# Expert-output combine before the second layer norm: the first gate weighting moved from the Vector engine to the Scalar engine, with a new `weighted` semaphore

A Trainium2 kernel in raw Bass, reviewed for correctness before it was run.

## The reference

~~~python
import math
import jax
import jax.numpy as jnp
from jax import lax
import numpy as np
D_MODEL = 1024
BATCH = 1
SEQ = 256
DEPTH = 2
GRID_W = 64
CTX_LEN = 256
F_GROUPS = 4
F_DIM = 64
F_WIDTH = F_GROUPS * F_DIM
A_HEADS = 4
A_DH = 64
A_DV = 2 * A_DH
A_QK_WIDTH = A_HEADS * 2 * A_DH
A_WIDTH = A_HEADS * A_DV
Q_BLOCK = 128
ROPE_BASE = 10000.0
G_GROUPS = 4
G_DIM = 64
G_WIDTH = G_GROUPS * G_DIM
CHUNK = 128
MIX_WIDTH = F_WIDTH + A_WIDTH + G_WIDTH
IN_COLS = F_WIDTH + 2 * A_QK_WIDTH + A_WIDTH + 2 * G_WIDTH
COL_SPLITS = [F_WIDTH, F_WIDTH + A_QK_WIDTH, F_WIDTH + 2 * A_QK_WIDTH, F_WIDTH + 2 * A_QK_WIDTH + A_WIDTH]
N_EXPERTS = 16
N_EXPERT_GROUPS = 4
EXPERTS_PER_GROUP = N_EXPERTS // N_EXPERT_GROUPS
TOP_K = 2
D_EXPERT = 512
LN_EPS = 1e-5
RMS_EPS = 1e-5
DEEPNORM_ALPHA = (2 * DEPTH) ** 0.25
DEEPNORM_BETA = (8 * DEPTH) ** -0.25
kernel_name = "hybrid_fourier_diffattn_sgu_moe_dit"
def _layernorm(x, g, b):
    xf = x.astype(jnp.float32)
    mu = jnp.mean(xf, axis=-1, keepdims=True)
    var = jnp.mean(jnp.square(xf - mu), axis=-1, keepdims=True)
    return ((xf - mu) * lax.rsqrt(var + LN_EPS) * g + b).astype(x.dtype)
def _modulate(h, shift, scale):
    return h * (1 + scale) + shift
def _axial_rope_tables(n):
    rows = n // GRID_W
    row = jnp.repeat(jnp.arange(rows, dtype=jnp.float32), GRID_W)
    col = jnp.tile(jnp.arange(GRID_W, dtype=jnp.float32), rows)
    half = A_DH // 2
    inv = ROPE_BASE ** (-jnp.arange(0, half, 2, dtype=jnp.float32) / half)
    ang = jnp.stack([row[:, None] * inv, col[:, None] * inv], axis=1)
    return jnp.cos(ang), jnp.sin(ang)
def _apply_axial_rope(t, cos, sin):
    shp = t.shape
    tr = t.reshape(shp[:-1] + (2, 2, A_DH // 4))
    t1, t2 = tr[..., 0, :], tr[..., 1, :]
    cs, sn = cos[:, None, None], sin[:, None, None]
    out = jnp.stack([t1 * cs - t2 * sn, t1 * sn + t2 * cs], axis=-2)
    return out.reshape(shp).astype(t.dtype)
def _split_groups(p):
    b, n, _ = p.shape
    f, q, k, v, g = jnp.split(p, COL_SPLITS, axis=-1)
    q = q.reshape(b, n, A_HEADS, 2, A_DH)
    k = k.reshape(b, n, A_HEADS, 2, A_DH)
    v = v.reshape(b, n, A_HEADS, A_DV)
    return f, q, k, v, g
def _fourier_mix(f, w):
    b, n, _ = f.shape
    fg = f.reshape(b, n, F_GROUPS, F_DIM).astype(jnp.float32)
    spec = jnp.fft.fftn(fg, axes=(1, 3), norm="ortho").real
    y = jnp.einsum('bngc,gcd->bngd', spec, w.astype(jnp.float32))
    return y.reshape(b, n, F_WIDTH).astype(f.dtype)
def _diff_attn_block(q, k, v, lam):
    s = jnp.einsum('bhcqd,bhckd->bhcqk', q, k).astype(jnp.float32) * (A_DH ** -0.5)
    p = jax.nn.softmax(s, axis=-1)
    a = p[:, :, 0] - lam * p[:, :, 1]
    return jnp.einsum('bhqk,bhkd->bhqd', a.astype(v.dtype), v)
def _latent_diff_attn(q, k_all, v_all, lam):
    b, h, _, n, dh = q.shape
    nb = n // Q_BLOCK
    qb = q.reshape(b, h, 2, nb, Q_BLOCK, dh).transpose(3, 0, 1, 2, 4, 5)
    out = lax.map(lambda qi: _diff_attn_block(qi, k_all, v_all, lam), qb)
    return out.transpose(1, 2, 0, 3, 4).reshape(b, h, n, A_DV)
def _diff_head_norm(o, gain, lam_init):
    of = o.astype(jnp.float32)
    of = of * lax.rsqrt(jnp.mean(of * of, axis=-1, keepdims=True) + RMS_EPS) * gain * (1 - lam_init)
    b, h, n, dv = o.shape
    return of.transpose(0, 2, 1, 3).reshape(b, n, h * dv).astype(o.dtype)
def _to_heads(q, k, v):
    return q.transpose(0, 2, 3, 1, 4), k.transpose(0, 2, 3, 1, 4), v.transpose(0, 2, 1, 3)
def _chunk_sgu(g, ln_g, ln_b, w_s, b_s):
    b, n, _ = g.shape
    g = jax.nn.gelu(g)
    u, v = jnp.split(g, 2, axis=-1)
    v = _layernorm(v, ln_g, ln_b)
    vc = v.reshape(b, n // CHUNK, CHUNK, G_GROUPS, G_DIM)
    mixed = jnp.einsum('bcpgd,gqp->bcqgd', vc, w_s) + jnp.swapaxes(b_s, 0, 1)[:, :, None]
    return u * mixed.reshape(b, n, G_WIDTH)
def _route(h, w_router, router_bias):
    b, t, _ = h.shape
    scores = jax.nn.sigmoid(jnp.einsum('btd,de->bte', h, w_router).astype(jnp.float32))
    sel = scores + router_bias.astype(jnp.float32)
    group_score = jnp.sum(lax.top_k(sel.reshape(b, t, N_EXPERT_GROUPS, EXPERTS_PER_GROUP), TOP_K)[0], axis=-1)
    gidx = jnp.argmax(group_score, axis=-1)
    gmask = gidx[..., None] == jnp.arange(N_EXPERT_GROUPS)
    emask = jnp.repeat(gmask, EXPERTS_PER_GROUP, axis=-1)
    _, idx = lax.top_k(jnp.where(emask, sel, -jnp.inf), TOP_K)
    w = jnp.take_along_axis(scores, idx, axis=-1)
    w = w / jnp.sum(w, axis=-1, keepdims=True)
    return jnp.sum(jax.nn.one_hot(idx, N_EXPERTS, dtype=jnp.float32) * w[..., None], axis=-2)
def _moe(h, gates, w1, w3, w2):
    y = jnp.zeros_like(h)
    for e in range(N_EXPERTS):
        a = jax.nn.silu(h @ w1[e]) * (h @ w3[e])
        y = y + gates[..., e:e + 1].astype(h.dtype) * (a @ w2[e])
    return y
def setup_inputs(seed: int = 0) -> dict:
    key = jax.random.key(seed)
    ks = jax.random.split(key, 22)
    D = D_MODEL
    f32 = jnp.float32
    def nrm(k, shape, scale):
        return jax.random.normal(k, shape, f32) * scale
    return {
        "x": nrm(ks[0], (BATCH, SEQ, D), 1.0),
        "c": nrm(ks[1], (BATCH, D), 1.0),
        "ctx": nrm(ks[2], (BATCH, CTX_LEN, D), 1.0),
        "c_ctx": nrm(ks[3], (D,), 1.0),
        "w_ada": nrm(ks[4], (DEPTH, D, 6 * D), 0.5 * D ** -0.5),
        "b_ada": nrm(ks[5], (DEPTH, 6 * D), 0.02),
        "w_in": nrm(ks[6], (DEPTH, D, IN_COLS), D ** -0.5),
        "w_fourier": nrm(ks[7], (DEPTH, F_GROUPS, F_DIM, F_DIM), F_DIM ** -0.5),
        "diff_lambda": nrm(ks[8], (DEPTH, 4, A_DH), 0.1),
        "diff_subln": 1.0 + nrm(ks[9], (DEPTH, A_DV), 0.02),
        "sgu_ln_g": 1.0 + nrm(ks[10], (DEPTH, G_WIDTH), 0.02),
        "sgu_ln_b": nrm(ks[11], (DEPTH, G_WIDTH), 0.02),
        "sgu_w": nrm(ks[12], (DEPTH, G_GROUPS, CHUNK, CHUNK), CHUNK ** -0.5),
        "sgu_b": 1.0 + nrm(ks[13], (DEPTH, G_GROUPS, CHUNK), 0.02),
        "w_out": nrm(ks[14], (DEPTH, MIX_WIDTH, D), DEEPNORM_BETA * MIX_WIDTH ** -0.5),
        "ln_g": 1.0 + nrm(ks[15], (DEPTH, 2, D), 0.02),
        "ln_b": nrm(ks[16], (DEPTH, 2, D), 0.02),
        "w_router": nrm(ks[17], (D, N_EXPERTS), D ** -0.5),
        "router_bias": nrm(ks[18], (N_EXPERTS,), 0.01),
        "moe_w1": nrm(ks[19], (DEPTH, N_EXPERTS, D, D_EXPERT), D ** -0.5),
        "moe_w3": nrm(ks[20], (DEPTH, N_EXPERTS, D, D_EXPERT), D ** -0.5),
        "moe_w2": nrm(ks[21], (DEPTH, N_EXPERTS, D_EXPERT, D), DEEPNORM_BETA * D_EXPERT ** -0.5),
    }
def reference(x, c, ctx, c_ctx, w_ada, b_ada, w_in, w_fourier, diff_lambda, diff_subln,
              sgu_ln_g, sgu_ln_b, sgu_w, sgu_b, w_out, ln_g, ln_b, w_router, router_bias,
              moe_w1, moe_w3, moe_w2):
    n = x.shape[1]
    cos, sin = _axial_rope_tables(n)
    c_act = jax.nn.silu(c)
    cc_act = jax.nn.silu(c_ctx)
    for l in range(DEPTH):
        last = l == DEPTH - 1
        mod_x = (c_act @ w_ada[l] + b_ada[l])[:, None, :]
        mod_c = cc_act @ w_ada[l] + b_ada[l]
        sh1, sc1, g1, sh2, sc2, g2 = jnp.split(mod_x, 6, axis=-1)
        csh1, csc1, cg1, csh2, csc2, cg2 = jnp.split(mod_c, 6, axis=-1)
        lam_init = 0.8 - 0.6 * math.exp(-0.3 * l)
        lp = diff_lambda[l].astype(jnp.float32)
        lam = jnp.exp(jnp.sum(lp[0] * lp[1])) - jnp.exp(jnp.sum(lp[2] * lp[3])) + lam_init
        px = _modulate(x, sh1, sc1) @ w_in[l]
        pc = _modulate(ctx, csh1, csc1) @ w_in[l]
        fx, qx, kx, vx, gx = _split_groups(px)
        fc, qc, kc, vc, gc = _split_groups(pc)
        qx = _apply_axial_rope(qx, cos, sin)
        kx = _apply_axial_rope(kx, cos, sin)
        qx_h, kx_h, vx_h = _to_heads(qx, kx, vx)
        qc_h, kc_h, vc_h = _to_heads(qc, kc, vc)
        k_all = jnp.concatenate([kc_h, kx_h], axis=3)
        v_all = jnp.concatenate([vc_h, vx_h], axis=2)
        att_x = _diff_head_norm(_latent_diff_attn(qx_h, k_all, v_all, lam), diff_subln[l], lam_init)
        mix_x = jnp.concatenate([
            _fourier_mix(fx, w_fourier[l]),
            att_x,
            _chunk_sgu(gx, sgu_ln_g[l], sgu_ln_b[l], sgu_w[l], sgu_b[l]),
        ], axis=-1)
        x = _layernorm(DEEPNORM_ALPHA * x + g1 * (mix_x @ w_out[l]), ln_g[l, 0], ln_b[l, 0])
        if not last:
            att_c = _diff_head_norm(_diff_attn_block(qc_h, kc_h, vc_h, lam), diff_subln[l], lam_init)
            mix_c = jnp.concatenate([
                _fourier_mix(fc, w_fourier[l]),
                att_c,
                _chunk_sgu(gc, sgu_ln_g[l], sgu_ln_b[l], sgu_w[l], sgu_b[l]),
            ], axis=-1)
            ctx = _layernorm(DEEPNORM_ALPHA * ctx + cg1 * (mix_c @ w_out[l]), ln_g[l, 0], ln_b[l, 0])
        hx = _modulate(x, sh2, sc2)
        yx = _moe(hx, _route(hx, w_router, router_bias), moe_w1[l], moe_w3[l], moe_w2[l])
        x = _layernorm(DEEPNORM_ALPHA * x + g2 * yx, ln_g[l, 1], ln_b[l, 1])
        if not last:
            hc = _modulate(ctx, csh2, csc2)
            yc = _moe(hc, _route(hc, w_router, router_bias), moe_w1[l], moe_w3[l], moe_w2[l])
            ctx = _layernorm(DEEPNORM_ALPHA * ctx + cg2 * yc, ln_g[l, 1], ln_b[l, 1])
    return x
_drawn_inputs = setup_inputs
def setup_inputs(seed=0):
    import zlib
    import numpy as np
    out = dict(_drawn_inputs(seed))
    spreads = {}
    factors = {'b_ada': 2.833,
     'diff_lambda': 8.0,
     'diff_subln': 25.701,
     'sgu_ln_g': 44.147,
     'sgu_ln_b': 36.405,
     'sgu_b': 38.259}
    for name, (base, spread) in spreads.items():
        noise = np.random.default_rng([zlib.crc32(name.encode()), seed]).standard_normal(out[name].shape)
        drawn = base * np.exp(spread * noise) if base else spread * noise
        out[name] = jnp.asarray(drawn.astype(out[name].dtype))
    for name, factor in factors.items():
        out[name] = (out[name] * factor).astype(out[name].dtype)
    return out
~~~

## The kernel before

This version passed the check below.

Parts that the change does not touch are left out, as marked.

~~~python
import math
from contextlib import ExitStack
import numpy as np
import concourse.bass as bass
from concourse import mybir
F32 = mybir.dt.float32
I32 = mybir.dt.int32
BF16 = mybir.dt.bfloat16
ALU = mybir.AluOpType
ACT = mybir.ActivationFunctionType
AXX = mybir.AxisListType.X
P = 128
D = 1024
KD = D // P
DEPTH = 2
SEQ = 256
GRID_W = 64
HEADS = 4
DH = 64
NEXP = 16
FE = 512
LN_EPS = 1e-5
ALPHA = float((2 * DEPTH) ** 0.25)
SLOTS = 6
SCALE = DH ** -0.5
BIG = 1e30
CAP = 4 * P
SPILL = 13
PAIRS = NEXP // 2
PER = (2, 1, 2, 1, 2, 2, 2, 2)
def tiles(L):
    return 4 if L < DEPTH - 1 else 2
CHUNKS = [("q", 256, 512, tiles), ("k", 768, 512, lambda L: 4), ("g", 1792, 512, tiles),
          ("f", 0, 256, tiles), ("v", 1280, 512, lambda L: 4)]
def units(L):
    return [(t, h) for t in range(tiles(L)) for h in range(HEADS)]
def mod_streams(L, c):
    return (0, 1) if tiles(L) == 4 or c < 4 else (0,)
COUNTS = {
    "h1_ready": lambda L: 4,
    "q_rot": lambda L: 2, "k_rot": lambda L: 2,
    "pad_zero": lambda L: 1,
    "sguv_ready": tiles, "sgu_ready": tiles,
    "bias_ready": lambda L: len(units(L)), "a_ready": lambda L: len(units(L)),
    "on_ready": tiles,
    "var_ready": lambda L: 4 * tiles(L), "rstd_ready": lambda L: 4 * tiles(L),
    "ln1_done": tiles, "hx_ready": tiles, "ln2_done": tiles,
    "pick_ready": lambda L: NEXP // 4, "mask_ready": lambda L: 1,
    "dest_ready": lambda L: 1, "mixed_ready": tiles,
    "ln1_scaled": tiles, "ln2_scaled": tiles, "h1_scaled": lambda L: 4, "hx_scaled": tiles,
}
def val(name, L, i):
    return sum(COUNTS[name](l) for l in range(L)) + i + 1
def norm_steps(T, kind):
    if kind == "ln1":
        return [(step, t) for t in range(T) for step in "ABC"]
    out = []
    for n in range(T + 2):
        out += [("A", n)] * (n < T) + [("B", n - 1)] * (0 <= n - 1 < T) + [("C", n - 2)] * (n >= 2)
    return out
def first_jobs(L):
    T = tiles(L)
    h = lambda t: [("hT", L, t)]
    if L == 0:
        out = h(0) + h(1) + [("q", L, 0)] + h(2) + [("q", L, 1)] + h(3)
    else:
        out = h(0) + [("q", L, 0)] + h(1) + [("k", L, 0)] + h(2) + [("q", L, 1), ("skip", 2)] + h(3)
    done = set(out)
    return out + [(name, L, t) for name, n in (("q", T), ("k", 4)) for t in range(n) if (name, L, t) not in done]
def plan_layer(L):
    T = tiles(L)
    def ada(cs, L=L):
        out = []
        for n, c in enumerate(cs):
            out.append(("ada", L, c))
            if n:
                out += [("mod", L, cs[n - 1], r) for r in mod_streams(L, cs[n - 1])]
        return out + [("mod", L, cs[-1], r) for r in mod_streams(L, cs[-1])]
    jobs = ada([0, 1, 2, 3]) if L == 0 else []
    jobs += [("ab", L), ("swT", L)]
    for job in first_jobs(L):
        jobs += [job + (hf,) for hf in range(2)] if job[0] == "hT" else [job]
    for name, _, _, n in CHUNKS[2:4]:
        jobs += [(name, L, t) for t in range(n(L))]
    jobs += [("qT", L, t) for t in range(T)] + [("kT", L, t) for t in range(4)]
    jobs += [("fT", L, t) for t in range(T)]
    jobs += [("v", L, t) for t in range(4)]
    jobs += [("fU", L, t) for t in range(T)]
    jobs += [("fY", L, s, pr) for s in range(T // 2) for pr in range(2)]
    jobs += [("sg", L, t) for t in range(T)]
    U = len(units(L))
    jobs += [("s", L, u, c) for u in range(2) for c in range(2)]
# ... lines 93 to 165 left out
def constants():
# ... lines 167 to 171 left out
    a64 = 2 * np.pi * np.outer(m, m) / DH
    blk = lambda w: np.kron(np.eye(2), w)
    half = DH // 2
    inv = (10000.0 ** (-np.arange(0, half, 2, dtype=np.float32) / half)).astype(np.float32)
    row = np.repeat(np.arange(SEQ // GRID_W, dtype=np.float32), GRID_W)
    col = np.tile(np.arange(GRID_W, dtype=np.float32), SEQ // GRID_W)
    an = np.stack([row[:, None] * inv, col[:, None] * inv], 1).astype(np.float64)
    cos, sin = np.cos(an), np.sin(an)
    rc = np.stack([cos, cos], 2).reshape(SEQ, DH)
    rs = np.stack([-sin, sin], 2).reshape(SEQ, DH)
    two = lambda w: w.reshape(2, P, -1).transpose(1, 0, 2).reshape(P, -1)
    sel = np.zeros((P, 2))
    for j in range(4):
        for r in range(2):
            sel[32 * j + r, r] = 1
    parts = {"ident": np.eye(P), "cn": two(cn), "sn": two(sn), "cc": blk(np.cos(a64)), "sc": blk(np.sin(a64)),
             "rc": two(rc), "rs": two(rs), "sel": sel,
             "down16": np.tile(np.arange(16, 0, -1), (P, 1)), "down4": np.tile(np.arange(4, 0, -1), (P, 1)),
             "iota": np.tile(np.arange(CAP), (P, 1)), "before": np.triu(np.ones((P, P)), 1), "one": np.ones((P, 1)),
             "token": np.arange(CAP).reshape(4, P).T,
             "token2": np.stack([np.tile(np.arange(P)[:, None], (1, 4)), np.tile(P * np.arange(4), (P, 1))],
# ... lines 193 to 200 left out
def backbone(nc, x, c, ctx, c_ctx, w_ada, b_ada, w_in, w_fourier, diff_lambda, diff_subln, sgu_ln_g, sgu_ln_b,
             sgu_w, sgu_b, w_out, ln_g, ln_b, w_router, router_bias, moe_w1, moe_w3, moe_w2, const, out):
    CAT = constants()[1]
    BANK, MOE_BASE = make_plan()
    RING, PLACE, RING_BASE = ring_plan()
    NCONST = const.shape[1]
    LAM_INIT = [0.8 - 0.6 * math.exp(-0.3 * l) for l in range(DEPTH)]
    es = ExitStack()
    with es:
        def sb(name, shape):
            return es.enter_context(nc.sbuf_tensor(name, shape, F32))
        def sem(name):
            return es.enter_context(nc.semaphore(name))
        X = sb("X", [P, 4, D])
        H = sb("H", [P, 4 * D])
        XT = sb("XT", [P, KD, 512])
        RA = sb("RA", [P, 2048])
        RB = sb("RB", [P, 2048])
        RC = sb("RC", [P, 2048])
        KT = sb("KT", [P, 2048])
        EX = sb("EX", [P, 4, 512])
        AT = sb("AT", [P, 2, 512])
        W = sb("W", [P, SLOTS, 4096])
        R4 = sb("R4", [P, 2, 512])
        CT = sb("CT", [P, KD, 32])
        CR = sb("CR", [P, 2, KD])
        CE = sb("CE", [P, 2, KD])
        C = sb("C", [P, NCONST])
        BA = sb("BA", [12 * DEPTH, 512])
        WF = sb("WF", [P, 2, P])
        AB = sb("AB", [P, 2, 2, P])
        SWT = sb("SWT", [P, 4, P])
        LM = sb("LM", [P, 4, DH])
        GAIN = sb("GAIN", [P, P])
        SG = sb("SG", [P, 2, 256])
        SB_ = sb("SB_", [P, 4])
        WR = sb("WR", [P, KD, NEXP])
        RBIAS = sb("RBIAS", [P, NEXP])
        JUNK = sb("JUNK", [P, P])
        ST = sb("ST", [P, 2, 6])
        MV = sb("MV", [P, 4, 2])
        VAR = sb("VAR", [P, 24, 4])
        RSTD = sb("RSTD", [P, 24, 4])
        HALF = sb("HALF", [P, 4])
        LAM = sb("LAM", [P, 8])
        MX = sb("MX", [P, 2, 2])
        NB = sb("NB", [P, 2, 2])
        SM = sb("SM", [P, 2, 2])
        RI = sb("RI", [P, 2, 2])
        SS = sb("SS", [P, 4, HEADS])
        ER = sb("ER", [P, 4, NEXP])
        SCO = sb("SCO", [P, 4, NEXP])
        SEL = sb("SEL", [P, 4, NEXP])
        WK = sb("WK", [P, 4, NEXP])
        OH = sb("OH", [P, 4, NEXP])
        GATE = sb("GATE", [P, 4, NEXP])
        PG = sb("PG", [P, 4, 6, 4])
        GS = sb("GS", [P, 4, 4])
        GM = sb("GM", [P, 4, 4])
        T1 = sb("T1", [P, 4, 1])
        OH2 = sb("OH2", [P, 4, NEXP])
        POS = sb("POS", [P, 4, NEXP])
        POSM = sb("POSM", [P, 4, NEXP])
        WK2 = sb("WK2", [P, 4, 2])
        DF = sb("DF", [P, 4, 2])
        CNT = sb("CNT", [P, 5, 17])
        IDX = es.enter_context(nc.sbuf_tensor("IDX", [P, 20], I32))
        IOTA16 = es.enter_context(nc.sbuf_tensor("IOTA16", [P, P], BF16))
        POS16 = es.enter_context(nc.sbuf_tensor("POS16", [P, 4, NEXP], BF16))
        TOKEN16 = es.enter_context(nc.sbuf_tensor("TOKEN16", [P, 4, 2], BF16))
        IXS = es.enter_context(nc.sbuf_tensor("IXS", [P, 2], I32))
        IXO = es.enter_context(nc.sbuf_tensor("IXO", [P, 1], I32))
        DEST = es.enter_context(nc.sbuf_tensor("DEST", [P, 4, 2], I32))
        META = es.enter_context(nc.sbuf_tensor("META", [1, DEPTH, 3, 17], I32))
        hx_rows = nc.dram_tensor("hx_rows", (CAP, D), F32).ap()
        y_rows = nc.dram_tensor("y_rows", (3 * CAP, D), F32).ap()
        PS = es.enter_context(nc.psum_tensor("PS", [P, 8, 512], F32))
# ... lines 278 to 280 left out
        IDENT = cst("ident")
        SH = RA[:, :].rearrange("p (s d) -> p s d", s=2)
        SCL = RB[:, :].rearrange("p (s d) -> p s d", s=2)
        GT = RC[:, :].rearrange("p (s d) -> p s d", s=2)
        VEC = [SH, SCL, GT, SH, SCL, GT]
        HR = H[:, :].rearrange("p (t d) -> p t d", t=4)
        QT = H[:, :].rearrange("p (c h t) -> p c h t", c=2, h=HEADS)
        QR = RA[:, :].rearrange("p (t d) -> p t d", t=4)
        VR = QR
        KR = RB[:, :].rearrange("p (t d) -> p t d", t=4)
        FT = RB[:, 0:1024].rearrange("p (t a c) -> p t a c", t=4, a=2)
        OB = KR
        GR = RC[:, :].rearrange("p (t d) -> p t d", t=4)
        KTv = KT[:, :].rearrange("p (h t) -> p h t", h=HEADS)
        LNR = KT[:, :].rearrange("p (a d) -> p a d", a=2)
        FR = AT[:, :, :].rearrange("p a (b d) -> p (a b) d", b=2)
        U = EX[:, :, :].rearrange("p t (a b c) -> p t a b c", a=2, b=2)
        XG = H[:, 0:2048].rearrange("p (b d) -> p b d", b=2)
        YO = H[:, 2048:4096].rearrange("p (b d) -> p b d", b=2)
        PB = XT[:, :, :].rearrange("p k n -> p (k n)").bitcast(BF16).rearrange("p (g t s) -> p g t s", g=4, t=4)
        XGT = XT[:, 0:4, :].rearrange("p (b k) (c s) -> p b (k c) s", b=2, c=4)
        XGO = XT[:, 4:6, :].rearrange("p a b -> p (a b)")
        PBO = XT[:, 6, :].rearrange("p (t s) -> p t s", t=4)
        G2 = H[:, :].rearrange("p (b k d) -> p b k d", b=2, k=2)
        SWR = EX[:, 3, :].rearrange("p (g q) -> p g q", g=4)
        bank_full = [sem(f"bank_full{b}") for b in range(8)]
        bank_free = [sem(f"bank_free{b}") for b in range(8)]
        w_full = [sem(f"w_full{s}") for s in range(SLOTS)]
        S = {name: sem(name) for name in COUNTS}
# ... lines 310 to 331 left out
        y_written = [sem(f"y_written{b}") for b in range(2)]
        g_in = [sem(f"g_in{b}") for b in range(2)]
        ix_ready = sem("ix_ready")
        spill_rows_in = [sem(f"spill_rows_in{L}") for L in range(DEPTH)]
        spill_written = [sem(f"spill_written{L}") for L in range(DEPTH)]
        spill_step = [sem(f"spill_step{L}") for L in range(DEPTH)]
        LAYER_DMAS = 5
        WF_DMAS = 4
# ... lines 340 to 375 left out
        def req(L, kind, t):
            order = ["sgu", "att", "ln1", "ln2"]
            return sum(4 * tiles(l) for l in range(L)) + order.index(kind) * tiles(L) + t
        block = es.enter_context(nc.Block())
        @block.sync
        def _(sp):
# ... lines 382 to 393 left out
            sp.dma_start(C[:, :], const).then_inc(const_in, 16)
            last = [None] * SLOTS
            order = [last_job(key) for key in RING if key[0] != "moe"]
            for key in RING:
                if key[0] == "moe":
                    L = key[1]
                    T = tiles(L)
                    mb = MOE_BASE[L]
                    for s in sorted(range(SLOTS), key=lambda s: order.index(last[s])):
                        full(sp, last[s])
                        moe_load(L, s // 3, s % 3, s // 3)
# ... lines 405 to 432 left out
                if key == ("in", key[1], "f") and key[1]:
                    for b in range(2):
                        sp.wait_ge(g_in[b], 16 * sum(tiles(l) for l in range(key[1])))
                if key == ("ada", 0, 3):
                    sp.dma_start(X[:, 0:2, :], x[0].rearrange("(t p) d -> p t d", p=P)).then_inc(x_in, 16)
# ... lines 438 to 441 left out
        def _(pool):
# ... lines 443 to 488 left out
            def spill_gather(L, before, j):
                wait_apart(pool, spill_step[L], (before + (j - 1)) * SPILL + 4)
                pool.indirect_dma_start(out=XGO, out_offset=None, in_=hx_rows,
                                        in_offset=bass.IndirectOffsetOnAxis(ap=IXO[:, 0:1], axis=0))\
                    .then_inc(spill_rows_in[L], 16)
# ... lines 494 to 518 left out
            def experts(L):
                mb = MOE_BASE[L]
                g0, k0 = 19 * L, (10 * L + 2, 9 * L + 1)
                pool.wait_ge(hx_written, 16 * sum(tiles(l) for l in range(L + 1)))
                read(pool, ("ix", L))
                def gather(p, col, count):
# ... lines 525 to 527 left out
                    else:
                        wait_apart(pool, ix_ready, count)
                    pool.indirect_dma_start(out=XG[:, p, :], out_offset=None, in_=hx_rows,
                                            in_offset=bass.IndirectOffsetOnAxis(ap=IXS[:, p:p + 1], axis=0))\
                        .then_inc(xg_in[p], 16)
                for p in range(2):
                    gather(p, slice(p, p + 1), g0 + p + 1)
                def next_gather(p, turned, arrived, col, count):
                    pool.wait_ge(bank_full[5], turned)
# ... lines 537 to 544 left out
                if L == 0:
                    pool.wait_ge(const_in, 16)
                    for p in range(2):
                        pool.dma_start(y_rows[0:1, P * p:P * p + P], IDENT[0:1, :]).then_inc(y_written[p], 16)
                        pool.wait_ge(y_written[p], 16)
                next_gather(0, mb[5] + 1, 16 * (10 * L + 1), slice(2, 3), g0 + 3)
                with pool.Fori(0, PAIRS) as i:
                    next_gather(1, i * 2 + (mb[5] + 2), i * 16 + 16 * k0[1], bass.ds(2 * i + 3, 1), i * 2 + (g0 + 4))
                    spill_ahead(L, i, 0)
                    rows_out(i, 0)
                    spill(L, i, 0)
                    next_gather(0, i * 2 + (mb[5] + 3), i * 16 + 16 * k0[0], bass.ds(2 * i + 4, 1), i * 2 + (g0 + 5))
                    spill_ahead(L, i, 1)
                    rows_out(i, 1)
                    spill(L, i, 1)
                for p in range(2):
                    pool.wait_ge(y_written[p], 16 * (PAIRS * (L + 1) + 1))
                    pool.wait_ge(xg_in[p], 16 * (10 - p) * (L + 1))
                pool.wait_ge(S["dest_ready"], val("dest_ready", L, 0))
                full_x17 = mb[5] + 1 + 2 * PAIRS
                pool.wait_ge(bank_full[5], full_x17)
                for t in range(tiles(L)):
                    if t >= 2:
                        pool.wait_ge(S["mixed_ready"], val("mixed_ready", L, t - 2))
                    for k in range(2):
                        pool.indirect_dma_start(out=G2[:, t % 2, k, :], out_offset=None, in_=y_rows[0:2 * P * tiles(L), :],
                                                in_offset=bass.IndirectOffsetOnAxis(ap=DEST[:, t, k:k + 1], axis=0))\
                            .then_inc(g_in[t % 2], 16)
            params(0)
            load_sgu_w(0)
# ... lines 575 to 603 left out
        def _(act):
# ... lines 605 to 607 left out
            act.wait_ge(c_in, 32)
            nc.scalar.activation(CE[:, :, :], CR[:, :, :], ACT.Exp, scale=-1.0).then_inc(cexp_ready, 1)
            def copy(dst, src, done):
                nc.scalar.activation(dst, src, ACT.Copy).then_inc(done, 1)
            def ada_rows(L, cs):
                for n, c_ in enumerate(cs):
# ... lines 614 to 636 left out
            for L in range(DEPTH):
                T = tiles(L)
# ... lines 639 to 658 left out
                for t in range(T):
                    key = ("qT", L, t)
                    ps = full(act, key).rearrange("p (h t) -> p h t", h=HEADS)
                    for cc in range(2):
                        a = 64 * cc
                        ins = nc.scalar.activation(QT[a:a + 64, cc, :, P * t:P * t + P], ps[a:a + 64], ACT.Copy)
                    ins.then_inc(freed(key), 1)
                for t in range(T):
# ... lines 667 to 675 left out
                UN = units(L)
                def exps(u):
# ... lines 678 to 682 left out
                    for cc in range(2):
                        key = ("s", L, u, cc)
                        ps = full(act, key)
                        ins = nc.scalar.activation(EX[:, 2 * (u % 2) + cc, 0:nk], ps[:, 0:nk], ACT.Exp,
                                                   bias=NB[:, u % 2, cc:cc + 1], scale=SCALE,
                                                   accum_out=SM[:, u % 2, cc:cc + 1]).then_inc(freed(key), 1)
                def turned_out(u):
# ... lines 690 to 696 left out
                def results_out(u):
                    t, h = UN[u]
                    key = ("pv", L, u)
                    ps = full(act, key)
                    nc.scalar.activation(OB[:, t, P * h:P * h + P], ps[:, 0:P], ACT.Copy)
                    if u:
                        read(act, ("pv", L, u - 1))
# ... lines 704 to 720 left out
                def router_exp(t):
                    key = ("rt", L, t)
                    ps = full(act, key)
                    nc.scalar.activation(ER[:, t, :], ps[:, 0:NEXP], ACT.Exp, scale=-1.0)\
                        .then_inc(freed(key), 1)
                for t in range(T):
# ... lines 727 to 740 left out
                def rows_turned(p, n4, n5):
                    for hf, n in ((0, n4), (1, n5)):
                        act.wait_ge(bank_full[4 + hf], n)
                        nc.scalar.activation(XGT[:, p, 4 * hf:4 * hf + 4, :],
                                             PS[:, 4 + hf, :].rearrange("p (k s) -> p k s", k=4), ACT.Copy)\
                            .then_inc(bank_free[4 + hf], 1)
                def spill(i, p):
# ... lines 748 to 750 left out
                    with act.If(cnt > P):
                        with act.Fori(1, T) as j:
                            with act.If(cnt > j * P):
                                v = (before + (j - 1)) * SPILL + 1
                                act.wait_ge(step, v + 4)
                                for hf in range(2):
                                    ins = nc.scalar.activation(XGT[:, p, 4 * hf:4 * hf + 4, :],
                                                               PS[:, 4 + hf, :].rearrange("p (k s) -> p k s", k=4),
                                                               ACT.Copy)
                                ins.then_inc(step, 1)
                                act.wait_ge(step, v + 6)
                                nc.scalar.activation(EX[:, p, :], PS[:, 2 * p, :], ACT.Silu).then_inc(step, 1)
                                act.wait_ge(step, v + 9)
                                nc.scalar.activation(AT[:, p, :], PS[:, 2 * p, :], ACT.Copy).then_inc(step, 1)
                                wait_apart(act, step, v + SPILL)
                            with act.Else():
                                act.nop()
                        act.nop()
                act.wait_ge(spill_step[L], 1)
                rows_turned(0, mb[4] + 1, mb[5] + 1)
                with act.Fori(0, PAIRS) as i:
                    def silu(p):
                        b = 2 * p
                        act.wait_ge(bank_full[b], i * 2 + (mb[b] + 1))
                        act.wait_ge(bank_free[b + 1], i + mb[b + 1])
                        nc.scalar.activation(EX[:, p, :], PS[:, b, :], ACT.Silu).then_inc(bank_free[b], 1)
                    def turned(p):
                        b = 2 * p
                        act.wait_ge(bank_full[b], i * 2 + (mb[b] + 2))
                        act.wait_ge(bank_full[7], i * 2 + (mb[7] - 1 + p))
                        nc.scalar.activation(AT[:, p, :], PS[:, b, :], ACT.Copy).then_inc(bank_free[b], 1)
                    def result(p):
                        act.wait_ge(bank_full[6], i * 2 + (mb[6] + 1 + p))
                        act.wait_ge(y_written[p], i * 16 + 16 * (PAIRS * L + 1))
                        nc.scalar.activation(YO[:, p, 0:512], PS[:, 6, :], ACT.Copy).then_inc(bank_free[6], 1)
                    silu(0)
                    rows_turned(1, i * 2 + (mb[4] + 2), i * 2 + (mb[5] + 2))
                    silu(1)
                    turned(0)
                    result(0)
                    spill(i, 0)
                    rows_turned(0, i * 2 + (mb[4] + 3), i * 2 + (mb[5] + 3))
                    turned(1)
                    result(1)
                    spill(i, 1)
                if L + 1 < DEPTH:
                    lambdas(L + 1)
            for t in range(2):
                act.wait_ge(S["ln2_done"], val("ln2_done", DEPTH - 1, t))
                act.dma_start(out[0, P * t:P * t + P, :], X[:, t, :]).then_inc(out_written, 16)
            act.wait_ge(out_written, 32)
        @block.vector
        def _(dve):
            steps = [0]
            def link(ins):
                steps[0] += 1
                ins.then_inc(dve_step, 1)
                dve.wait_ge(dve_step, steps[0])
            dve.memset(WF[:, :, :].rearrange("p a b -> p (a b)"), 0.0).then_inc(wf_zero, 1)
            link(dve.memset(CT[:, :, :].rearrange("p a b -> p (a b)"), 0.0))
            dve.wait_ge(c_in, 32)
            dve.wait_ge(cexp_ready, 1)
            link(dve.tensor_scalar(CE[:, :, :], CE[:, :, :], 1.0, None, ALU.add))
            link(dve.reciprocal(CE[:, :, :], CE[:, :, :]))
            dve.tensor_tensor(CT[:, :, 0:2].rearrange("p k s -> p s k"), CE[:, :, :], CR[:, :, :], ALU.mult).then_inc(cT_ready, 1)
            def lam(L):
                dve.wait_ge(layer_small_in, 16 * LAYER_DMAS * (L + 1))
                for j in range(2):
                    link(dve.tensor_tensor(JUNK2, LM[:, 2 * j, :], LM[:, 2 * j + 1, :], ALU.mult))
                    ins = dve.tensor_reduce(LAM[:, j:j + 1], JUNK2, AXX, ALU.add)
                    if j == 0:
                        link(ins)
                ins.then_inc(lam_sum, 1)
                dve.wait_ge(lam_exp, L + 1)
                link(dve.tensor_tensor(LAM[:, 4:5], LAM[:, 2:3], LAM[:, 3:4], ALU.subtract))
                link(dve.tensor_scalar(LAM[:, 5:6], LAM[:, 4:5], LAM_INIT[L], None, ALU.add))
                link(dve.tensor_scalar(GAIN[:, :], GAIN[:, :], 1.0 - LAM_INIT[L], None, ALU.mult))
            JUNK2 = JUNK[:, 0:DH]
            def ada_copy(L, cs):
                for c_ in cs:
                    key = ("ada", L, c_)
                    ps = full(dve, key)
                    if c_ >= 2 or L:
                        pc, pL = (c_ - 2, L) if c_ >= 2 else (c_ + 10, L - 1)
                        full(dve, ("mod", pL, pc, mod_streams(pL, pc)[-1]))
                    dve.tensor_copy(R4[:, c_ % 2, :], ps).then_inc(freed(key), 1)
            def modulate(t, done):
                dve.scalar_tensor_tensor(out=HR[:, t, :], in0=SCL[:, t // 2, :], scalar=1.0, in1=X[:, t, :],
                                         op0=ALU.add, op1=ALU.mult).then_inc(done, 1)
            def ask(r, n, src, scale, eps):
                dve.tensor_scalar(VAR[:, r, 0:n], src, scale, eps, ALU.mult, ALU.add).then_inc(S["var_ready"], 1)
            def stats(L, kind, t):
                for hf in range(2):
# ... lines 844 to 868 left out
            for L in range(DEPTH):
                T = tiles(L)
# ... lines 871 to 928 left out
                UN = units(L)
                def maxima(u):
# ... lines 931 to 937 left out
                    link(ins)
                    dve.tensor_scalar(NB[:, u % 2, :], MX[:, u % 2, :], -SCALE, None, ALU.mult)\
                        .then_inc(S["bias_ready"], 1)
                def combine(u):
# ... lines 942 to 996 left out
                t1 = T1[:, 0:T, :]
                bc16 = lambda a: a.to_broadcast([P, T, NEXP])
                down16 = cst("down16").unsqueeze(1).to_broadcast([P, T, NEXP])
                down4 = cst("down4").unsqueeze(1).to_broadcast([P, T, 4])
                link(dve.tensor_scalar(sc, ER[:, 0:T, :], 1.0, None, ALU.add))
                link(dve.reciprocal(sc, sc))
                link(dve.tensor_tensor(sl, sc, RBIAS[:, :].unsqueeze(1).to_broadcast([P, T, NEXP]), ALU.add))
# ... lines 1004 to 1024 left out
                dve.tensor_tensor(mask, oh2, oh, ALU.add).then_inc(S["mask_ready"], 1)
                wp = WK2[:, 0:T, :]
                for k, o in enumerate((oh, oh2)):
                    link(dve.tensor_tensor(wk, o, sc, ALU.mult))
# ... lines 1029 to 1037 left out
                ps, pm = POS[:, 0:T, :], POSM[:, 0:T, :]
                link(dve.tensor_scalar(pm, ps, 1.0, None, ALU.add))
                link(dve.tensor_tensor(pm, pm, mask, ALU.mult))
                link(dve.tensor_scalar(pm, pm, -1.0, None, ALU.add))
                if L == 0:
                    link(dve.memset(IDX[:, :], 0))
# ... lines 1044 to 1064 left out
                for j in range(1, T):
                    link(dve.scalar_tensor_tensor(out=CNT[:, 1, 1:17], in0=CNT[:, 0, 1:17], scalar=float(P * j),
                                                  in1=CNT[:, 1, 1:17], op0=ALU.is_gt, op1=ALU.add))
                link(dve.tensor_scalar(CNT[:, 2, :], CNT[:, 2, :], 1.0, None, ALU.add))
                link(dve.tensor_tensor_scan(CNT[:, 3, :], CNT[:, 2, :], CNT[:, 1, :], 0.0, ALU.mult, ALU.add))
                link(dve.tensor_tensor_scan(CNT[:, 4, :], CNT[:, 2, :], CNT[:, 0, :], 0.0, ALU.mult, ALU.add))
# ... lines 1071 to 1074 left out
                for k, o in enumerate((oh, oh2)):
                    link(dve.tensor_tensor(wk, o, ps, ALU.mult))
                    link(dve.tensor_reduce(DF[:, 0:T, k:k + 1], wk, AXX, ALU.add))
                dve.tensor_copy(DEST[:, 0:T, :], DF[:, 0:T, :]).then_inc(S["dest_ready"], 1)
                mb = MOE_BASE[L]
                def spill_picks(i, p, before, j):
# ... lines 1081 to 1084 left out
                    for t in range(T):
                        o = a + P if isinstance(j, int) else j * P + a
                        ins = dve.tensor_scalar(PBO[:, t, :], C[:, o:o + P] if isinstance(j, int) else C[:, bass.ds(o, P)],
                                                POSM[:, t, bass.ds(2 * i + p, 1)], None, ALU.is_equal)
                    ins.then_inc(step, 1)
                    dve.wait_ge(step, v + 2)
# ... lines 1091 to 1104 left out
                                v = (before + (j - 1)) * SPILL + 1
                                dve.wait_ge(step, v + 7)
                                dve.tensor_tensor(EX[:, 2 + p, :], PS[:, 2 * p + 1, :], EX[:, p, :], ALU.mult)\
                                    .then_inc(step, 1)
                                dve.wait_ge(step, v + 11)
                                dve.wait_ge(y_written[p], i * 16 + 16 * (PAIRS * L + 2))
                                for hf in range(2):
                                    ins = dve.tensor_copy(YO[:, p, 512 * hf:512 * hf + 512], PS[:, 6 + hf, :])
                                ins.then_inc(step, 1)
                                wait_apart(dve, step, v + SPILL)
                                with dve.If(cnt > (j + 1) * P):
                                    spill_picks(i, p, before, j + 1)
                            with dve.Else():
                                dve.nop()
                        dve.nop()
                dve.wait_ge(spill_step[L], 1)
                with dve.Fori(0, PAIRS) as i:
                    def product(p):
                        b = 2 * p + 1
                        dve.wait_ge(bank_full[b], i + (mb[b] + 1))
                        dve.wait_ge(bank_free[b - 1], i * 2 + (mb[b - 1] + 1))
                        dve.wait_ge(bank_full[b - 1], i * 2 + mb[b - 1])
                        dve.tensor_tensor(EX[:, 2 + p, :], PS[:, b, :], EX[:, p, :], ALU.mult)\
                            .then_inc(bank_free[b], 1)
                    def result(p):
                        dve.wait_ge(bank_full[7], i * 2 + (mb[7] + 1 + p))
                        dve.wait_ge(y_written[p], i * 16 + 16 * (PAIRS * L + 1))
                        dve.tensor_copy(YO[:, p, 512:1024], PS[:, 7, :]).then_inc(bank_free[7], 1)
                    product(0)
                    spill_ahead(i, 0)
                    product(1)
                    result(0)
                    spill(i, 0)
                    spill_ahead(i, 1)
                    result(1)
                    spill(i, 1)
                if L + 1 < DEPTH:
                    lam(L + 1)
                for l, c_ in [(L, 10), (L, 11)] + [(L + 1, c) for c in range(4) if L + 1 < DEPTH]:
                    for r in mod_streams(l, c_):
                        read(dve, ("mod", l, c_, r))
                for step, t in norm_steps(T, "ln2"):
                    if step == "A":
                        dve.wait_ge(g_in[t % 2], 32 * (sum(tiles(l) for l in range(L)) // 2 + t // 2 + 1))
                        g0, g1 = G2[:, t % 2, 0, :], G2[:, t % 2, 1, :]
                        link(dve.tensor_scalar(g0, g0, WK2[:, t, 0:1], None, ALU.mult))
                        link(dve.scalar_tensor_tensor(out=g0, in0=g1, scalar=WK2[:, t, 1:2], in1=g0,
                                                      op0=ALU.mult, op1=ALU.add))
                        link(dve.tensor_tensor(g0, g0, GT[:, t // 2, :], ALU.mult))
                        dve.scalar_tensor_tensor(out=X[:, t, :], in0=X[:, t, :], scalar=ALPHA, in1=g0,
                                                 op0=ALU.mult, op1=ALU.add).then_inc(S["mixed_ready"], 1)
                        dve.wait_ge(S["mixed_ready"], val("mixed_ready", L, t))
                        stats(L, "ln2", t)
                    elif step == "B":
                        normalise(L, "ln2", t, S["ln2_scaled"])
                    elif L + 1 < DEPTH:
                        dve.wait_ge(S["ln2_done"], val("ln2_done", L, t))
                        for n in (t // 2, t // 2 + 2):
                            if n < T and n <= t + 2:
                                dve.wait_ge(S["mixed_ready"], val("mixed_ready", L, n))
                        modulate(t, S["h1_scaled"])
        @block.tensor
        def _(pe):
            def claim(key):
                b, n = BANK[key]
                if n > 1:
                    pe.wait_ge(bank_free[b], n - 1)
                return PS[:, b, :], bank_full[b]
            def weights(key):
                s, n = PLACE[key]
                pe.wait_ge(w_full[s], 16 * n)
                return slot(key)
            def spread(L, c_):
                read(pe, ("ada", L, c_))
                for r in mod_streams(L, c_):
                    ps, done = claim(("mod", L, c_, r))
                    a = CAT["sel"][0] + r
                    pe.matmul(ps, C[:, a:a + 1].to_broadcast([P, P]), R4[:, c_ % 2, :], start=True, stop=True)\
                        .then_inc(done, 1)
            def ada(L, cs):
                for n, c_ in enumerate(cs):
                    ps, done = claim(("ada", L, c_))
                    w = weights(("ada", L, c_))
                    pe.matmul(ps[0:32, :], IDENT[0:12 * DEPTH, 12 * L + c_:12 * L + c_ + 1].to_broadcast([12 * DEPTH, 32]), BA[:, :],
                              start=True, stop=False)
                    for k in range(KD):
                        a = 32 * (k % 4)
                        mm = pe.matmul(ps[a:a + 32, :], CT[:, k, :], w[:, k, :], start=(0 < k < 4), stop=(k >= 4),
                                       tile_position=(0, a))
# ... lines 1194 to 1202 left out
            for L in range(DEPTH):
                T = tiles(L)
# ... lines 1205 to 1219 left out
                turn(("swT", L), [SWR[:, g, :] for g in range(4)])
                def project(name, c0, cw, n, only=None):
                    w = weights(("in", L, name))
                    for t in range(n(L)) if only is None else (only,):
                        for hf in range(2):
                            read(pe, ("hT", L, t, hf))
# ... lines 1226 to 1281 left out
                UN = units(L)
# ... lines 1283 to 1462 left out
                pe.wait_ge(spill_step[L], 1)
                rows(0, 16 * (10 * L + 1), lambda b: mb[b] + 1)
                with pe.Fori(0, PAIRS) as i:
                    def first(p):
# ... lines 1467 to 1481 left out
                    first(0)
                    rows(1, i * 16 + 16 * (9 * L + 1), lambda b: i * 2 + (mb[b] + 2))
                    first(1)
                    spill_ahead(i, 0)
                    second(0)
                    spill(i, 0)
                    rows(0, i * 16 + 16 * (10 * L + 2), lambda b: i * 2 + (mb[b] + 3))
                    spill_ahead(i, 1)
                    second(1)
                    spill(i, 1)
_INS = ["x", "c", "ctx", "c_ctx", "w_ada", "b_ada", "w_in", "w_fourier", "diff_lambda", "diff_subln", "sgu_ln_g",
        "sgu_ln_b", "sgu_w", "sgu_b", "w_out", "ln_g", "ln_b", "w_router", "router_bias", "moe_w1", "moe_w3", "moe_w2"]
def kernel(**inputs):
# ... lines 1495 to 1500 left out
    for name in _INS:
        a = _np.ascontiguousarray(inputs[name])
        arrays[f"in_{name}"] = a
        args.append(nc.dram_tensor(f"in_{name}", a.shape, _mybir.dt.from_np(a.dtype), kind="ExternalInput").ap())
    table = constants()[0]
    arrays["in_const"] = table
    args.append(nc.dram_tensor("in_const", table.shape, _mybir.dt.float32, kind="ExternalInput").ap())
    args.append(nc.dram_tensor("out_0", (1, SEQ, D), _mybir.dt.float32, kind="ExternalOutput").ap())
# ... lines 1509 to 1512 left out
~~~

## The change

After the expert loop, each token tile's two expert rows are gathered into `G2`, scaled by their gate weights and summed. The change takes the first scaling, `g0 * WK2[:, t, 0:1]`, off the Vector engine and runs it on the Scalar engine as a `Copy` activation with a per-partition scale. A new counter `weighted`, one increment per tile, tells the Vector engine when `g0` is ready. The aim is to shorten the Vector engine's serial chain in the ln2 tail by using a Scalar engine that is idle there.

~~~diff
--- before.py
+++ after.py
@@ -45,9 +45,9 @@
     "on_ready": tiles,
     "var_ready": lambda L: 4 * tiles(L), "rstd_ready": lambda L: 4 * tiles(L),
     "ln1_done": tiles, "hx_ready": tiles, "ln2_done": tiles,
     "pick_ready": lambda L: NEXP // 4, "mask_ready": lambda L: 1,
-    "dest_ready": lambda L: 1, "mixed_ready": tiles,
+    "dest_ready": lambda L: 1, "weighted": tiles, "mixed_ready": tiles,
     "ln1_scaled": tiles, "ln2_scaled": tiles, "h1_scaled": lambda L: 4, "hx_scaled": tiles,
 }
 def val(name, L, i):
     return sum(COUNTS[name](l) for l in range(L)) + i + 1
@@ -792,8 +792,13 @@
                     rows_turned(0, i * 2 + (mb[4] + 3), i * 2 + (mb[5] + 3))
                     turned(1)
                     result(1)
                     spill(i, 1)
+                act.wait_ge(S["dest_ready"], val("dest_ready", L, 0))
+                for t in range(T):
+                    act.wait_ge(g_in[t % 2], 32 * (sum(tiles(l) for l in range(L)) // 2 + t // 2 + 1))
+                    g0 = G2[:, t % 2, 0, :]
+                    nc.scalar.activation(g0, g0, ACT.Copy, scale=WK2[:, t, 0:1]).then_inc(S["weighted"], 1)
                 if L + 1 < DEPTH:
                     lambdas(L + 1)
             for t in range(2):
                 act.wait_ge(S["ln2_done"], val("ln2_done", DEPTH - 1, t))
@@ -1144,11 +1149,11 @@
                     for r in mod_streams(l, c_):
                         read(dve, ("mod", l, c_, r))
                 for step, t in norm_steps(T, "ln2"):
                     if step == "A":
+                        g0, g1 = G2[:, t % 2, 0, :], G2[:, t % 2, 1, :]
                         dve.wait_ge(g_in[t % 2], 32 * (sum(tiles(l) for l in range(L)) // 2 + t // 2 + 1))
-                        g0, g1 = G2[:, t % 2, 0, :], G2[:, t % 2, 1, :]
-                        link(dve.tensor_scalar(g0, g0, WK2[:, t, 0:1], None, ALU.mult))
+                        dve.wait_ge(S["weighted"], val("weighted", L, t))
                         link(dve.scalar_tensor_tensor(out=g0, in0=g1, scalar=WK2[:, t, 1:2], in1=g0,
                                                       op0=ALU.mult, op1=ALU.add))
                         link(dve.tensor_tensor(g0, g0, GT[:, t // 2, :], ALU.mult))
                         dve.scalar_tensor_tensor(out=X[:, t, :], in0=X[:, t, :], scalar=ALPHA, in1=g0,
~~~

## The check

The check is the build for the chip, then a run in the instruction-level simulator with its race detector on. The run must end, and the outputs must be finite and agree with the reference within bounds. The ways it can end:

A. it passes
B. a data race: two accesses to the same memory (SBUF, PSUM or DRAM) that nothing orders, a PSUM bank conflict among them
C. a semaphore race: a wait that different increments can meet, or an increment or clear that is not ordered with a wait and can change what the wait sees
D. deadlock or hang: instructions wait on each other for ever, whether the build finds the cycle, the simulator stops, or the run times out
E. NaN or inf turns up in an output or on the way
F. wrong values: finite, but they differ from the reference by more than the check allows
G. a read of memory that was never written or still holds another tile's data, or an access out of bounds
H. the build refuses the kernel: no space, an operand or instruction that the hardware rules do not allow, or a check of the builder such as low-precision accumulation
I. the chip stops the program with an error

## The review, before the run

**Order of waits across engines (most risk).** The new Scalar loop runs over all `T` tiles before `lambdas(L + 1)`. Take L = 0, where `tiles(0)` is 4.

- Scalar, t = 0: waits `g_in[0]` >= 32*(0+0+1) = 32. The pool issues tiles 0 and 1 with no `mixed_ready` wait, so this is met. For t = 1, `g_in[1]` >= 32 is met too.
- Scalar, t = 2: waits `g_in[0]` >= 32*(0+1+1) = 64. The second 32 come from the tile 2 gathers, which reuse `G2[:, 0]`. The pool holds them with `if t >= 2: pool.wait_ge(S["mixed_ready"], val("mixed_ready", L, t - 2))`, so it needs `mixed_ready` >= 1.
- `mixed_ready` is incremented by the Vector engine in ln2 step A of tile 0.
- Before `norm_steps(T, "ln2")`, the Vector engine runs `if L + 1 < DEPTH: lam(L + 1)`. With L = 0 that is `lam(1)`, which contains `dve.wait_ge(lam_exp, L + 1)`, so it needs `lam_exp` >= 2.
- The body of `lambdas` is not shown. By its name and its place it supplies the exponentials that `lam` waits for: `lambdas(1)` gives the second increment of `lam_exp`. That call now stands after the whole `weighted` loop.

The cycle is: Scalar at t = 2 waits for the tile 2 gather; the pool waits for `mixed_ready` of tile 0; Vector waits in `lam(1)` for `lam_exp`; Scalar reaches `lambdas(1)` only after t = 3. Each engine runs its stream in order, so none can step past its wait.

Before the change, Scalar went straight from the expert loop to `lambdas(L + 1)` and the cycle was absent. Layer 1 would be safe, with two tiles and no further `lam`, but layer 0 comes first. Calling `lambdas(L + 1)` ahead of the new loop would open the cycle.

**Could something excuse it?** The only escape is `lam_exp` reaching 2 from elsewhere. The visible code gives no other place for layer 1's exponentials, and `lam(1)` produces their input `lam_sum` only in this window.

**Races on `G2`.** The gather writes `g0` and Scalar reads it after the full 32 on `g_in`. Vector reads `g0` after `dve.wait_ge(S["weighted"], val("weighted", L, t))`. The next gather into the slot waits for `mixed_ready`, which follows Vector's last use. Ordered.

**`g1`.** Vector keeps its own `g_in` wait before reading it. Safe.

**`WK2`.** Scalar waits `dest_ready`, which Vector increments after the linked gate computation. No later write of `WK2` in layer 0 can overtake Scalar's reads, because Vector waits on `weighted` for every tile.

**Aliasing with `XG` and `YO`.** Both live in `H`. The pool waits `y_written`, `xg_in` and `bank_full[5]` before the gathers, and Scalar follows the gathers. Safe.

**Counts.** `weighted` is in `COUNTS` as `tiles`: 4 + 2 increments against `val` targets 1..4 and 5..6. `g_in` in layer 1 is 32*(2+0+1) = 96 per slot, after 64 from layer 0. Right. One more semaphore does not exhaust the 256 on the core, of which some are reserved.

**Removed `link`.** The dropped `tensor_scalar` took its own `dve_step` increment with it, and `steps[0]` counts emitted links. Consistent.

**Operand and numerics.** The Trainium skill's page "ScalarE: Activation LUTs" allows a per-partition pointer operand as scale. `Copy` over 1024 fp32 elements in place is an ordinary SBUF operation, and the product agrees with the old one within rounding. A builder restriction on a pointer scale with `Copy` is a small risk.

**Least trust:** the position of the new Scalar loop relative to `lambdas(L + 1)`, against `lam(L + 1)` ahead of ln2 on Vector.

A 3%, B 1%, C 1%, D 92%, E 0.5%, F 0.5%, G 0.5%, H 1%, I 0.5%.

Forecast: D

## The result

The version deadlocked.

~~~text
DeadlockException: Deadlock detected!
simulate(): machine quiescent with 20 timeline(s) still parked — deadlock:
  core 0 I-1985: parked on SemWait { wait: SyncWait { sync_type: semaphore, id: 170, ant_name: Some("g_in0"), wait_mode: sem_ge_imm, wait_value: Some(64), wait_reg: None }, receive_overhead_ns: 8 }
  core 0 I-1987: parked on DeviceAcquire { device: Engine { engine: Activation, component: WAIT_STAGE }, role: OTHER, parts: DeviceParts { mask: 65535, mode: 0 } }
  core 0 I-1989: parked on DeviceAcquire { device: Engine { engine: Activation, component: WAIT_STAGE }, role: OTHER, parts: DeviceParts { mask: 65535, mode: 0 } }
  core 0 I-1991: parked on DeviceAcquire { device: Engine { engine: Activation, component: WAIT_STAGE }, role: OTHER, parts: DeviceParts { mask: 65535, mode: 0 } }
  core 0 I-1993: parked on DeviceAcquire { device: Engine { engine: Activation, component: WAIT_STAGE }, role: OTHER, parts: DeviceParts { mask: 65535, mode: 0 } }
  core 0 I-1995: parked on DeviceAcquire { device: Engine { engine: Activation, component: WAIT_STAGE }, role: OTHER, parts: DeviceParts { mask: 65535, mode: 0 } }
  core 0 I-1997: parked on DeviceAcquire { device: Engine { engine: Activation, component: WAIT_STAGE }, role: OTHER, parts: DeviceParts { mask: 65535, mode: 0 } }
  core 0 I-1999: parked on DeviceAcquire { device: Engine { engine: Activation, component: WAIT_STAGE }, role: OTHER, parts: DeviceParts { mask: 65535, mode: 0 } }
  core 0 I-2001: parked on DeviceAcquire { device: Engine { engine: Activation, component: WAIT_STAGE }, role: OTHER, parts: DeviceParts { mask: 65535, mode: 0 } }
  core 0 I-252: parked on SemWait { wait: SyncWait { sync_type: semaphore, id: 170, ant_name: Some("g_in0"), wait_mode: sem_ge_imm, wait_value: Some(64), wait_reg: None }, receive_overhead_ns: 0 }
  core 0 I-3510: parked on SemWait { wait: SyncWait { sync_type: semaphore, id: 163, ant_name: Some("lam_exp"), wait_mode: sem_ge_imm, wait_value: Some(2), wait_reg: None }, receive_overhead_ns: 7 }
  core 0 I-3512: parked on DeviceAcquire { device: Engine { engine: DVE, component: WAIT_STAGE }, role: OTHER, parts: DeviceParts { mask: 65535, mode: 0 } }
  core 0 I-3514: parked on DeviceAcquire { device: Engine { engine: DVE, component: WAIT_STAGE }, role: OTHER, parts: DeviceParts { mask: 65535, mode: 0 } }
  core 0 I-3523: parked on DeviceAcquire { device: Engine { engine: DVE, component: WAIT_STAGE }, role: OTHER, parts: DeviceParts { mask: 65535, mode: 0 } }
  core 0 I-6116: p
~~~

## The repair

A later version passed the same check. Against the failing version:

~~~diff
--- before.py
+++ after.py
@@ -787,25 +787,25 @@
                     rows_turned(1, i * 2 + (mb[4] + 2), i * 2 + (mb[5] + 2))
                     silu(1)
                     turned(0)
                     result(0)
                     spill(i, 0)
                     rows_turned(0, i * 2 + (mb[4] + 3), i * 2 + (mb[5] + 3))
                     turned(1)
                     result(1)
                     spill(i, 1)
+                if L + 1 < DEPTH:
+                    lambdas(L + 1)
                 act.wait_ge(S["dest_ready"], val("dest_ready", L, 0))
                 for t in range(T):
                     act.wait_ge(g_in[t % 2], 32 * (sum(tiles(l) for l in range(L)) // 2 + t // 2 + 1))
                     g0 = G2[:, t % 2, 0, :]
                     nc.scalar.activation(g0, g0, ACT.Copy, scale=WK2[:, t, 0:1]).then_inc(S["weighted"], 1)
-                if L + 1 < DEPTH:
-                    lambdas(L + 1)
             for t in range(2):
                 act.wait_ge(S["ln2_done"], val("ln2_done", DEPTH - 1, t))
                 act.dma_start(out[0, P * t:P * t + P, :], X[:, t, :]).then_inc(out_written, 16)
             act.wait_ge(out_written, 32)
         @block.vector
         def _(dve):
             steps = [0]
             def link(ins):
                 steps[0] += 1
~~~

## Which parts matter

Each of these was run through the same check:

- only the part of the repair at lines 796 to 796 (from `act.wait_ge(S["dest_ready"], val("dest_ready", L, 0))`) of the failing version: passed the check
- only the part of the repair at lines 801 to 802 (from `if L + 1 < DEPTH:`) of the failing version: deadlocked, as before

## Why

**The fault.** The new Scalar loop, which runs over all `T` tiles, was placed before `lambdas(L + 1)`. In layer 0, `tiles(0)` is 4. Three in-order streams then close a cycle. In code order:

- **Scalar**, after the expert loop: `act.wait_ge(g_in[t % 2], ...)` for t = 0, 1, 2, 3, and only then `lambdas(1)`.
- **Vector**, after its expert loop: `lam(1)`, which holds `dve.wait_ge(lam_exp, L + 1)`. Only after that comes ln2 step A of tile 0, which increments `mixed_ready`.
- **Pool**, after the expert loop: the gathers of tiles 0 and 1 without a `mixed_ready` wait. For tile 2 it runs `pool.wait_ge(S["mixed_ready"], val("mixed_ready", L, t - 2))` before the gathers that raise `g_in[0]` again.

**The arithmetic.** Scalar's target for layer 0, t = 2 is 32*(0 + 1 + 1) = 64 on `g_in[0]`. The two gathers of tile 0 bring 32; the other 32 must come from tile 2. Those need `mixed_ready` >= 1, which lies behind `lam_exp` >= 2 on Vector. The second `lam_exp` increment lies in `lambdas(1)`, behind Scalar's t = 2 and t = 3. So Scalar waits for Pool, Pool for Vector, and Vector for Scalar.

**The tool text.**

- I-1985 is parked on `g_in0` >= 64, with Activation instructions queued behind it. On Scalar, in the code shown, 64 on that semaphore is the target of layer 0, t = 2 only: t = 0 asks 32, and layer 1 asks 96.
- I-3510 is parked on `lam_exp` >= 2, with DVE instructions queued behind it. That is `L + 1` inside `lam(1)`.
- I-252 also waits for `g_in0` >= 64. This fits Sync's `sp.wait_ge(g_in[b], 16 * sum(tiles(l) for l in range(key[1])))` in layer 1, 16*4 = 64. It is a bystander held up by the same missing gathers.
- The message breaks off at I-6116, so Pool's wait does not appear in it. That link comes from the code.

**The repair.** It has two parts: a call to `lambdas(L + 1)` above the `dest_ready` wait, and the removal of the call below the loop.

The first part alone, the change at line 796, passed. It leaves the old call in place, so `lambdas(1)` is issued twice, and the check accepted that. The early call is therefore what breaks the cycle. `lam(1)` increments `lam_sum` before it waits on `lam_exp`, so the input that an early `lambdas(1)` needs does not lie behind that wait. Vector then goes on to step A of tile 0, raises `mixed_ready`, and Pool fetches tile 2.

The second part alone, the removal at lines 801 to 802, deadlocked. It leaves no `lambdas(1)` in the code shown, so the second `lam_exp` increment has no visible source. The removal cures nothing by itself; it drops the duplicate call once the early one exists.

The repair cures the ordering and does not merely silence the checker. It changes no wait, target or count, only the place where the missing increment is issued. The `weighted` counter, the new `dest_ready` wait, the in-place `ACT.Copy` and the removal of the `tensor_scalar` are all kept in the version that passed, so they are not to blame.

**Not settled.** The body of `lambdas` is left out. That it increments `lam_exp` is inferred from its place, from the `lam_exp` wait and from the runs; that it takes its input from `lam(1)` by way of `lam_sum` is inferred too. The duplicate call in the first partial run was accepted, but what it does to `LAM` is not shown. The message of the second partial run is not shown either.

## On a chip

It would hang on a chip too, since the cycle is made of ordinary semaphore waits in the kernel's own instruction streams and needs no particular timing. The Trainium skill's page "Debugging Trainium Hangs" gives an unsatisfiable set of semaphore waits as a usual cause of hangs, and the run would end in the execution timeout. No run on a chip is shown.

## The review in hindsight

The review forecast D and gave the cause. The deciding step was to place the new loop and `lambdas(L + 1)` in Scalar's order, then ask what Vector runs before ln2 step A: "`lam(1)`, which contains `dve.wait_ge(lam_exp, L + 1)`, so it needs `lam_exp` >= 2." With the target of 64 worked out for t = 2 and Pool's `mixed_ready` wait quoted, the cycle was complete, and both numbers stand in the tool's message.

It said plainly that the body of `lambdas` was not visible and inferred the increment. The partial runs bear that out. The fix it suggested in passing, calling `lambdas(L + 1)` ahead of the new loop, is the part that passed on its own.

At least one waiter is absent from its account: Sync's layer 1 wait on `g_in[b]`, which fits I-252. It takes no part in the cycle, so the forecast was not affected.

## What to carry to other kernels

When a new wait is added to one engine's stream, look at every instruction that now stands behind it and ask which other engines need the increments those instructions make. In a loop whose buffers turn over, work out the first trip that needs a refill: here trips 0 and 1 needed gathers that no `mixed_ready` wait holds, and trip 2 depended on Vector's progress in ln2. Check whether work that another engine is waiting for stands behind a wait that depends on that engine; if it is moved ahead, check its own waits and operands again in the new place.
